# A change to a kernel

A Trainium2 kernel in Tile for eight cores. Each change is traced through the code before it is run; then its result is given, and at the end why.

## The inputs

From the reference program:

~~~python
D_MODEL = 2048
BATCH = 1
SEQ = 256
DEPTH = 1
CHUNK = 64
HEAD_DIM = 64
SWA_HEADS = (D_MODEL // 2) // HEAD_DIM
SWA_KV_HEADS = 2
SWA_GROUP = SWA_HEADS // SWA_KV_HEADS
WINDOW = 128
WINDOW_CHUNKS = WINDOW // CHUNK
BAND = WINDOW_CHUNKS * CHUNK
SB_HEADS = (D_MODEL // 2) // HEAD_DIM
SB_BLOCK = 128
NUM_BUCKETS = 32
MAX_DISTANCE = 128
W_QA = SWA_HEADS * HEAD_DIM
W_KVA = SWA_KV_HEADS * HEAD_DIM
W_SB = SB_HEADS * HEAD_DIM
MIX_WIDTH = W_QA + W_SB
IN_WIDTH = W_QA + 2 * W_KVA + 3 * W_SB
SPLITS = (W_QA, W_QA + W_KVA, W_QA + 2 * W_KVA, W_QA + 2 * W_KVA + W_SB, W_QA + 2 * W_KVA + 2 * W_SB)
D_FF = -(-8 * D_MODEL // (3 * 256)) * 256
N_MOD = 6
EPS = 1e-6
kernel_name = "hybrid_swa_sink_stickbreak_adaln_block"
_drawn_inputs = setup_float32
def setup_float32(seed: int = 0) -> dict:
    key = jax.random.key(0)
    ks = jax.random.split(key, 20)
    f32 = jnp.float32
    nrm = lambda k, shape, s: jax.random.normal(k, shape, f32) * s
    return {
        "x": nrm(ks[0], (BATCH, SEQ, D_MODEL), 1.0),
        "c": nrm(ks[1], (BATCH, D_MODEL), 1.0),
        "w_ada": nrm(ks[2], (DEPTH, D_MODEL, N_MOD * D_MODEL), 0.5 * D_MODEL ** -0.5),
        "b_ada": nrm(ks[3], (DEPTH, N_MOD * D_MODEL), 0.01),
        "g_mix": 1.0 + nrm(ks[4], (DEPTH, D_MODEL), 0.02),
        "w_in": nrm(ks[5], (DEPTH, D_MODEL, IN_WIDTH), D_MODEL ** -0.5),
        "b_in": nrm(ks[6], (DEPTH, IN_WIDTH), 0.02),
        "rel_bias": nrm(ks[7], (NUM_BUCKETS, SWA_HEADS), 0.5),
        "sinks": nrm(ks[8], (DEPTH, SWA_HEADS), 1.0),
        "g_out_a": 1.0 + nrm(ks[9], (DEPTH, W_QA), 0.02),
        "g_out_b": 1.0 + nrm(ks[10], (DEPTH, W_SB), 0.02),
        "w_o": nrm(ks[11], (DEPTH, MIX_WIDTH, D_MODEL), MIX_WIDTH ** -0.5),
        "b_o": nrm(ks[12], (DEPTH, D_MODEL), 0.02),
        "g_ffn": 1.0 + nrm(ks[13], (DEPTH, D_MODEL), 0.02),
        "w_gate": nrm(ks[14], (DEPTH, D_MODEL, D_FF), D_MODEL ** -0.5),
        "w_up": nrm(ks[15], (DEPTH, D_MODEL, D_FF), D_MODEL ** -0.5),
        "w_down": nrm(ks[16], (DEPTH, D_FF, D_MODEL), D_FF ** -0.5),
        "g_final": 1.0 + nrm(ks[17], (D_MODEL,), 0.02),
    }
def setup_float32(seed=0):
    import zlib
    import numpy as np
    out = dict(_drawn_inputs(seed))
    spreads = {}
    factors = {'b_ada': 3.798,
     'g_mix': 8.0,
     'b_in': 3.714,
     'sinks': 8.0,
     'g_out_a': 8.0,
     'g_out_b': 8.0,
     'b_o': 8.0,
     'g_ffn': 8.0,
     'g_final': 2.838}
    for name, (base, spread) in spreads.items():
        noise = np.random.default_rng([zlib.crc32(name.encode()), seed]).standard_normal(out[name].shape)
        drawn = base * np.exp(spread * noise) if base else spread * noise
        out[name] = __import__('jax').numpy.asarray(drawn.astype(out[name].dtype))
    for name, factor in factors.items():
        out[name] = (out[name] * factor).astype(out[name].dtype)
    return out
def setup_inputs():
    return {k: jnp.asarray(v).astype(jnp.bfloat16) for k, v in setup_float32(0).items()}
~~~

## The kernel

This version passes the check below.

~~~python
import math
import numpy as np
import ml_dtypes
import concourse.bass as bass
from concourse import mybir
BF = mybir.dt.bfloat16
F32 = mybir.dt.float32
F16 = mybir.dt.float16
AF = mybir.ActivationFunctionType
OP = mybir.AluOpType
AX = mybir.AxisListType
ALL = ("core_a", "core_b", "hbm")
EPS = 1e-6
def input_shard_spec():
    return {
        "x": (None, None, ALL),
        "g_mix": (None, ALL),
        "w_in": (None, ALL, None),
        "rel_bias": (None, ALL),
        "sinks": (None, ALL),
        "g_out_a": (None, ALL),
        "g_out_b": (None, ALL),
        "w_o": (None, None, ALL),
        "b_o": (None, ALL),
        "g_ffn": (None, ALL),
        "w_gate": (None, None, ALL),
        "w_up": (None, None, ALL),
        "w_down": (None, ALL, None),
        "g_final": (ALL,),
    }
def t5_bucket(rel):
    n = np.abs(rel)
    nf = np.maximum(n, 1).astype(np.float32)
    scale = np.float32(math.log(128 / 8))
    large = 8 + (np.log(nf / np.float32(8)) / scale * np.float32(8)).astype(np.int32)
    large = np.minimum(large, 15)
    return (rel > 0).astype(np.int32) * 16 + np.where(n < 8, n, large)
def build_consts():
    p = np.arange(128)
    c = {}
    c["ident"] = np.eye(128)
    c["ones"] = np.ones((128, 128))
    c["negtri"] = -(p[:, None] > p[None, :]).astype(np.float32)
    c["negones"] = -np.ones((128, 128))
    c["mneg"] = np.where(p[:, None] < p[None, :], 0.0, -30000.0)
    z = np.zeros((128, 136))
    z[p, 7 + (p % 16) * 8] = 1
    c["zsel"] = z
    c["ma"] = (p[:, None] // 8 == p[None, :] // 8).astype(np.float32)
    c["selk"] = ((p[:, None] == p[None, :] % 64) & (p[:, None] < 64)).astype(np.float32)
    rel = np.arange(320) - 191
    er = np.zeros((128, 320))
    bucket = t5_bucket(rel)
    ok = (rel >= -127) & (rel <= 127)
    er[bucket[ok], np.arange(320)[ok]] = 1
    c["er"] = er
    kp = np.arange(-64, 128)
    q = p[:, None]
    valid = np.where(q < 64, kp[None, :] < 64, kp[None, :] >= 0)
    c["smask"] = np.where(valid, 0.0, -1e30)
    off, cols = {}, 0
    for k, v in c.items():
        off[k] = (cols, v.shape[1])
        cols += v.shape[1]
    return np.concatenate([c[k] for k in c], axis=1).astype(ml_dtypes.bfloat16), off
def kernel(tc, ins, outs):
    nc = tc.nc
    G = [list(range(8))]
    cnp, coff = build_consts()
    cdram = nc.inline_tensor(cnp, name="consts")
    ET = mybir.EngineType
    from contextlib import ExitStack
    with ExitStack() as es:
        es.enter_context(tc.manual_schedule())
        sb = es.enter_context(tc.sbuf_pool(name="sb", bufs=1))
        pp = es.enter_context(tc.psum_pool(name="pp", bufs=8))
        dr = es.enter_context(tc.tile_pool(name="dr", bufs=1, space=bass.MemoryType.DRAM))
        sb4 = es.enter_context(tc.sbuf_pool(name="sb4", bufs=5))
        sbs = es.enter_context(tc.sbuf_pool(name="sbs", bufs=3))
        def T(shape, dt, name):
            return sb.tile(shape, dt, name=name)
        def TB(shape, dt, name):
            return sb4.tile(shape, dt, name=name, tag="big")
        def TS(shape, dt, name, tag):
            return sbs.tile(shape, dt, name=name, tag=tag)
        def bank(dt=F32):
            n = 512 if dt == F32 else 1024
            return pp.tile([128, n], dt, name="ps", tag="ps")
        def mm(out, lhsT, rhs, start, stop):
            nc.tensor.matmul(out, lhsT, rhs, start=start, stop=stop, skip_group_check=True)
        cst = T([128, cnp.shape[1]], BF, "cst")
        def C(name, lo=0, hi=None):
            o, n = coff[name]
            return cst[:, o + lo:o + (n if hi is None else hi)]
        ident = C("ident")
        onesb = C("ones")
        x_own = T([128, 2, 256], BF, "x_own")
        ccol = T([128, 16], BF, "ccol")
        ada1 = [TB([128, 4, 2, 256], BF, f"ada1{q}") for q in range(4)]
        sbw = es.enter_context(tc.sbuf_pool(name="sbw", bufs=1))
        w_in = sbw.tile([128, 2, 4352], BF, name="w_in", tag="wA")
        ada2 = sbw.tile([128, 16, 3, 256], BF, name="ada2", tag="wbig")
        adag = T([128, 16, 256], BF, "adag")
        w_o = T([128, 16, 256], BF, "w_o")
        rows1 = T([14, 128], BF, "rows1")
        rows2 = T([9, 128], BF, "rows2")
        vrow = T([1, 192], BF, "vrow")
        relb = T([32, 2], BF, "relb")
        sink = T([128, 2], BF, "sink")
        st1_r = T([128, 8, 2], F32, "st1_r")
        rkv = T([128, 8, 256], F16, "rkv")
        rqa = T([128, 8, 256], F16, "rqa")
        rqs = T([128, 8, 256], F16, "rqs")
        rks = T([128, 8, 256], F16, "rks")
        rvs = T([128, 8, 256], F16, "rvs")
        og = [T([128, 8, 260], BF, f"og{t}") for t in range(2)]
        yg = [T([128, 8, 260], BF, f"yg{t}") for t in range(2)]
        x1r = [T([128, 256], BF, f"x1r{t}") for t in range(2)]
        gr = T([128, 512], BF, "gr")
        rD = [r[:].bitcast(BF).rearrange("p r f -> p (r f)") for r in (rks, rvs)]
        fin = [rqa[:].bitcast(BF), rqs[:].bitcast(BF)]
        recvs = [r[:] for r in (st1_r, rkv, rqa, rqs, rks, rvs, *og, *yg, *x1r, gr)]
        NR = len(recvs)
        cc = es.enter_context(tc.collective(replica_groups=G, shared_outs=recvs, sems=NR + 9))
        sem_iter = iter(cc.sems)
        def bcast(dst, src, **kw):
            sem = next(sem_iter)
            inc = cc.remote_dma_broadcast_einops(dst, src, remote_sem=sem, **kw)
            cc.wait_inc(sem, inc, acquire=[dst])
        def gather(dst, src):
            bcast(dst, src, repeat="R p f -> S p R f")
        def gather_bits(dst, src):
            sem = next(sem_iter)
            I32 = mybir.dt.int32
            inc = cc.remote_dma_broadcast_einops(dst.bitcast(I32), src.bitcast(I32), remote_sem=sem, repeat="R p f -> S p R f")
            cc.wait_inc(sem, inc, acquire=[dst])
        def a2a_tok(dst, src, pat):
            bcast(dst, src, rearrange=pat, sizes={"S": 8})
        spid = nc.sync.partition_id()
        gpid = nc.gpsimd.partition_id()
        nc.scalar.dma_start(out=x_own[:], in_=ins["x"][0].rearrange("(t p) d -> p t d", p=128))
        nc.scalar.dma_start(out=ccol[:], in_=ins["c"][0].rearrange("(p k) -> p k", p=128))
        nc.scalar.dma_start(out=relb[:], in_=ins["rel_bias"][:, :])
        nc.scalar.dma_start(out=cst[:], in_=cdram[:, :])
        nc.scalar.preload_act_table_set("natural_log_exp_and_others")
        warm = T([128, 512], BF, "warm")
        nc.vector.memset(warm[:], 1.0)
        wps = bank()
        def warm_up(n):
            for i in range(n):
                mm(wps[:], warm[:, 0:128], warm[:], True, True)
        warm_up(8)
        qaZ = T([128, 2, 256], F16, "qaZ")
        qsZ = T([128, 2, 256], F16, "qsZ")
        nc.vector.memset(qaZ[:], 0.0)
        nc.vector.memset(qsZ[:], 0.0)
        pn = T([128, 2, 2, 256], F16, "pn")
        nc.vector.memset(pn[:, 1, :, 0:64], 0.0)
        onesf = T([128, 128], F32, "onesf")
        nc.vector.memset(onesf[:], 1.0)
        nhalf = T([128, 2], F32, "nhalf")
        nc.vector.memset(nhalf[:], -0.5)
        epsc = T([128, 1], F32, "epsc")
        nc.vector.memset(epsc[:], EPS)
        st1 = T([128, 2], F32, "st1")
        for t in range(2):
            junk = TS([128, 256], F32, f"junkx{t}", "junk")
            nc.vector.scalar_tensor_tensor(out=junk[:], in0=x_own[:, t, :], scalar=1.0, in1=x_own[:, t, :], op0=OP.mult, op1=OP.mult, accum_out=st1[:, t:t + 1])
        cact = T([128, 16], F16, "cact")
        ce = T([128, 16], F32, "ce")
        nc.scalar.activation(out=ce[:], in_=ccol[:], func=AF.Exp, scale=-1.0)
        nc.vector.tensor_scalar(ce[:], ce[:], 1.0, None, OP.add)
        nc.vector.reciprocal(out=ce[:], in_=ce[:])
        nc.vector.tensor_tensor(out=cact[:], in0=ce[:], in1=ccol[:], op=OP.mult)
        hist = []
        depth = [4]
        SYNC = mybir.DependencyInfo(mybir.DependencyClass.Sync, mybir.DependencyReason.DATA)
        def ld(out, in_):
            i = nc.sync.dma_start(out=out, in_=in_)
            if len(hist) >= depth[0]:
                tc.add_manual_dep(i.ins, hist[-depth[0]].ins.name, SYNC, reason="prefetch depth")
            hist.append(i)
        adav = ins["w_ada"][0].rearrange("(p k) (j c) -> p k j c", p=128, j=6)
        for q in range(4):
            for j in range(2):
                ld(ada1[q][:, :, j, :], adav[:, 4 * q:4 * q + 4, j, bass.ds(spid * 256, 256)])
        relB = T([32, 2, 128], BF, "relB")
        nc.vector.tensor_copy(out=relB[:], in_=relb[:].unsqueeze(2).to_broadcast([32, 2, 128]))
        trow = T([128, 320, 2], BF, "trow")
        for h in range(2):
            ps = bank()
            mm(ps[:, 0:320], relB[:, h, :], C("er")[0:32, :], True, True)
            nc.vector.tensor_copy(out=trow[:, :, h], in_=ps[:, 0:320])
        warm_up(3)
        skew = dr.tile([128 * 640], BF, name="skew")
        nc.sync.dma_start(out=skew[:].rearrange("(p f) -> p f", p=128), in_=trow[:].rearrange("p u h -> p (u h)"))
        winv = ins["w_in"][0].rearrange("(b p) c -> p b c", p=128)
        for lo, hi in ((1280, 2304), (2304, 3328), (1024, 1280), (0, 1024), (3328, 4352)):
            if hi - lo > 256:
                for b in range(2):
                    ld(w_in[:, b, lo:hi], winv[:, b, lo:hi])
            else:
                ld(w_in[:, :, lo:hi], winv[:, :, lo:hi])
            if lo == 1280:
                bsk = T([128, 192, 2], BF, "bsk")
                nc.sync.dma_start(out=bsk[:].rearrange("p k h -> p (k h)"), in_=skew[254:254 + 128 * 638].rearrange("(p f) -> p f", p=128)[:, 0:384])
        def ld_ada2(j):
            for q in range(4):
                ld(ada2[:, 4 * q:4 * q + 4, j, :], adav[:, 4 * q:4 * q + 4, 2 + j, bass.ds(spid * 256, 256)])
        def r2(ap):
            return ap.rearrange("o (b p) -> (o b) p", p=128)
        gq = nc.gpsimd
        badv = ins["b_ada"][0].rearrange("(j c) -> j c", j=6)
        gq.dma_start(out=rows1[0:2, :], in_=r2(ins["g_mix"][:, :]))
        for b in range(2):
            gq.dma_start(out=rows1[2 + 6 * b:8 + 6 * b, :], in_=badv[:, bass.ds(gpid * 256 + 128 * b, 128)])
        gather(st1_r[:], st1[:])
        kv = gpid // 4
        bq = ins["b_in"][0]
        b3 = bq[1280:4352].rearrange("(j c) -> j c", j=3)
        gq.dma_start(out=rows2[0:3, :], in_=b3[:, bass.ds(gpid * 128, 128)])
        gq.dma_start(out=rows2[3:4, :], in_=ins["b_in"][:, bass.ds(gpid * 128, 128)])
        gq.dma_start(out=rows2[4:5, 0:64], in_=ins["b_in"][:, bass.ds(kv * 64 + 1024, 64)])
        gq.dma_start(out=rows2[4:5, 64:128], in_=ins["b_in"][:, bass.ds(kv * 64 + 1024, 64)])
        gq.dma_start(out=vrow[:, 0:64], in_=ins["b_in"][:, bass.ds(kv * 64 + 1152, 64)])
        gq.dma_start(out=vrow[:, 64:192], in_=ins["b_in"][:, bass.ds(gpid * 128 + 3328, 128)])
        gq.dma_start(out=rows2[5:6, :], in_=ins["g_out_a"][:, :])
        gq.dma_start(out=rows2[6:7, :], in_=ins["g_out_b"][:, :])
        gq.dma_start(out=rows2[7:9, :], in_=r2(ins["g_ffn"][:, :]))
        gq.dma_start(out=sink[:], in_=ins["sinks"][:, :].to_broadcast([128, 2]))
        bo_bc = T([128, 256], BF, "bo_bc")
        gsend = T([128, 512], BF, "gsend")
        def late_small():
            gq.dma_start(out=bo_bc[:], in_=ins["b_o"][:, :].to_broadcast([128, 256]))
            gq.dma_start(out=gsend[:, 256:512], in_=ins["g_final"][:].unsqueeze(0).to_broadcast([128, 256]))
        def cast(src, dt, name):
            t = T([128, 128], dt, name)
            nc.vector.tensor_copy(out=t[:], in_=src)
            return t
        ident16 = cast(ident, F16, "ident16")
        negtri16 = cast(C("negtri"), F16, "negtri16")
        negones16 = cast(C("negones"), F16, "negones16")
        identf = cast(ident, F32, "identf")
        maf = cast(C("ma"), F32, "maf")
        def rstd_of(ssq, n, name, w):
            ms = T([128, w], F32, name + "_ms")
            r = T([128, w], F32, name + "_r")
            nc.vector.tensor_scalar(ms[:], ssq, 1.0 / n, EPS, OP.mult, OP.add)
            nc.gpsimd.tensor_tensor(out=r[:], in0=ms[:], in1=nhalf[:, 0:w], op=OP.pow)
            return r
        def rstd_act(ssq, n, name, w):
            r = T([128, w], F32, name + "_r")
            nc.scalar.activation(out=r[:], in_=ssq, func=AF.Ln, scale=1.0 / n, bias=epsc[:, 0:1])
            nc.scalar.activation(out=r[:], in_=r[:], func=AF.Exp, scale=-0.5)
            return r
        def bcast_cols(r, w, name):
            d = TS([128, w, 128], F32, name + "_d", "junk")
            for i in range(w):
                nc.vector.tensor_scalar(d[:, i, :], identf[:], r[:, i:i + 1], None, OP.mult)
            ps = bank()
            mm(ps[:, 0:128 * w], onesf[:], d[:].rearrange("p w f -> p (w f)"), True, True)
            o = T([128, w, 128], F32, name + "_b")
            nc.scalar.copy(out=o[:].rearrange("p w f -> p (w f)"), in_=ps[:, 0:128 * w])
            return o
        ssx = T([128, 2], F32, "ssx")
        nc.vector.tensor_reduce(out=ssx[:], in_=st1_r[:].rearrange("p r s -> p s r"), axis=AX.X, op=OP.add)
        rx = rstd_act(ssx[:], 2048, "rx", 2)
        xn = T([128, 2, 256], F16, "xn")
        for t in range(2):
            nc.vector.tensor_scalar(xn[:, t, :], x_own[:, t, :], rx[:, t:t + 1], None, OP.mult)
        mp1 = bank()
        def mod1(q, j):
            for b in range(2):
                for k in range(4 * q, 4 * q + 4):
                    mm(mp1[:, 2 * j + b:2 * j + b + 1], ada1[q][:, k - 4 * q, j, 128 * b:128 * b + 128], cact[:, k:k + 1], q == 0 and j == 0 and b == 0 and k == 0, k == 15)
        for q in range(2):
            for j in range(2):
                mod1(q, j)
                warm_up(1)
        xnp = bank(F16)
        for t in range(2):
            for b in range(2):
                nc.tensor.transpose(xnp[:, b * 256 + t * 128:b * 256 + t * 128 + 128], xn[:, t, b * 128:b * 128 + 128], ident16[:])
        c1p = bank(BF)
        nc.tensor.transpose(c1p[:, 0:14], rows1[:], ident[0:14, 0:14])
        cv1 = T([128, 14], F32, "cv1")
        nc.vector.tensor_copy(out=cv1[:], in_=c1p[:, 0:14])
        for q in range(2, 4):
            for j in range(2):
                mod1(q, j)
                warm_up(1 if q + j < 4 else 4)
        sh1 = T([128, 2], F32, "sh1")
        A1 = T([128, 2], F32, "A1")
        bad = cv1[:, 2:14].rearrange("p (b j) -> p j b", j=6)
        nc.vector.tensor_tensor(out=sh1[:], in0=mp1[:, 0:2], in1=bad[:, 0, :], op=OP.add)
        nc.vector.tensor_tensor(out=A1[:], in0=mp1[:, 2:4], in1=bad[:, 1, :], op=OP.add)
        nc.vector.scalar_tensor_tensor(out=A1[:], in0=A1[:], scalar=1.0, in1=cv1[:, 0:2], op0=OP.add, op1=OP.mult)
        hT = T([128, 2, 256], F16, "hT")
        for b in range(2):
            nc.vector.tensor_scalar(hT[:, b, :], xnp[:, b * 256:b * 256 + 256], A1[:, b:b + 1], sh1[:, b:b + 1], OP.mult, OP.add)
        bm = T([128, 2, 192], BF, "bm")
        for h in range(2):
            nc.gpsimd.tensor_tensor(out=bm[:, h, :], in0=bsk[:, :, h], in1=C("smask"), op=OP.add)
        ev = [0]
        def evac(out, in_):
            ev[0] += 1
            if ev[0] % 2 == 1:
                return nc.vector.tensor_copy(out=out, in_=in_)
            return nc.scalar.copy(out=out, in_=in_)
        PROJ = {"qa": 0, "qs": 1280, "ks": 2304, "vs": 3328}
        PDST = {"qa": rqa, "qs": rqs, "ks": rks, "vs": rvs}
        stile = {}
        def proj(nm, parts=range(4)):
            base = PROJ[nm]
            if nm not in stile:
                stile[nm] = TB([128, 8, 256], F16, "s" + nm)
            s = stile[nm]
            for i in parts:
                ps = bank()
                for u in range(2):
                    for b in range(2):
                        c0 = base + 128 * (2 * i + u)
                        mm(ps[:, 256 * u:256 * u + 256], w_in[:, b, c0:c0 + 128], hT[:, b, :], u == 0 and b == 0, b == 1)
                last = evac(s[:, 2 * i:2 * i + 2, :].rearrange("p s f -> p (s f)"), ps[:])
            if i == 3:
                bcast(PDST[nm][:], s[:], rearrange="R p S f -> S p R f")
            return last
        proj("qs")
        proj("ks")
        skv = TB([128, 8, 256], F16, "skv")
        kvs = T([128, 2, 256], F16, "kvs")
        wkv = T([128, 2, 2, 128], BF, "wkv")
        for j in range(2):
            nc.vector.tensor_copy(out=wkv[:, :, :, 64 * j:64 * j + 64], in_=w_in[:, :, 1024 + 128 * j:1152 + 128 * j].rearrange("p b (h c) -> p b h c", h=2))
        ps = bank()
        for h in range(2):
            for b in range(2):
                mm(ps[:, 256 * h:256 * h + 256], wkv[:, b, h, :], hT[:, b, :], h == 0 and b == 0, b == 1)
        evac(kvs[:, 0, :], ps[:, 0:256])
        evac(kvs[:, 1, :], ps[:, 256:512])
        for h in range(2):
            nc.vector.tensor_copy(out=skv[:, 4 * h:4 * h + 4, :], in_=kvs[:, h, :].unsqueeze(1).to_broadcast([128, 4, 256]))
        bcast(rkv[:], skv[:], rearrange="R p S f -> S p R f")
        proj("qa")
        gate_ins = proj("vs")
        late_small()
        c2p = bank(BF)
        nc.tensor.transpose(c2p[:, 0:9], rows2[:], ident[0:9, 0:9])
        cv2 = T([128, 9], F32, "cv2")
        nc.vector.tensor_copy(out=cv2[:], in_=c2p[:, 0:9])
        q8 = T([128, 2], F32, "q8")
        for i in range(2):
            nc.vector.tensor_scalar(q8[:, i:i + 1], cv2[:, 3 * i:3 * i + 1], 0.125, None, OP.mult)
        def mod_mm(src):
            ps = bank()
            for b in range(2):
                for k in range(16):
                    mm(ps[:, b:b + 1], src[:, k, 128 * b:128 * b + 128], cact[:, k:k + 1], b == 0 and k == 0, k == 15)
            return ps
        def mod_add(ps, j, name):
            o = T([128, 2], F32, name)
            nc.vector.tensor_tensor(out=o[:], in0=ps[:, 0:2], in1=bad[:, j, :], op=OP.add)
            return o
        def mod_col(src, j, name):
            return mod_add(mod_mm(src), j, name)
        def mod_rows(src, j, name, out):
            ps = mod_mm(src)
            yield
            col = mod_add(ps, j, name + "_c")
            d = TS([128, 2, 128], F32, name + "_d", "junk")
            for b in range(2):
                nc.gpsimd.tensor_scalar(d[:, b, :], identf[:], col[:, b:b + 1], None, OP.mult)
            yield
            ps = bank()
            mm(ps[:, 0:256], onesf[:], d[:].rearrange("p w f -> p (w f)"), True, True)
            nc.scalar.copy(out=out, in_=ps[:, 0:256])
            yield
        def psum_sum(lhsT, r, ps):
            for R in range(8):
                mm(ps[:, 0:256], lhsT, r[:, R, :], R == 0, R == 7)
        def zero_padded_q(dst, r, col):
            ps = bank()
            psum_sum(ident, r, ps)
            nc.vector.tensor_scalar(dst[0:64, 0, :], ps[0:64, 0:256], cv2[0:64, col:col + 1], 0.125, OP.add, OP.mult)
            nc.scalar.activation(out=dst[64:128, 1, :], in_=ps[64:128, 0:256], func=AF.Identity, bias=q8[64:128, col // 3:col // 3 + 1], scale=0.125)
        depth[0] = 3
        after_vs = len(hist)
        ld_ada2(0)
        tc.add_manual_dep(hist[after_vs].ins, gate_ins.ins.name, SYNC, reason="exchanges first")
        wov = ins["w_o"][0].rearrange("(k p) c -> p k c", p=128)
        for q in range(4):
            ld(w_o[:, 4 * q:4 * q + 4, :], wov[:, 4 * q:4 * q + 4, :])
        zero_padded_q(qsZ, rqs, 0)
        ps = bank()
        psum_sum(ident, rks, ps)
        ksT = T([128, 256], F16, "ksT")
        nc.vector.tensor_scalar(ksT[:], ps[:, 0:256], cv2[:, 1:2], None, OP.add)
        ps = bank()
        psum_sum(C("selk"), rkv, ps)
        kkT = T([128, 256], F16, "kkT")
        nc.scalar.activation(out=kkT[:], in_=ps[:, 0:256], func=AF.Identity, bias=cv2[:, 4:5])
        az, zs, ls, sp = [], [], [], []
        def logits(t):
            nb = t + 1
            z = bank()
            for h in range(2):
                for kb in range(nb):
                    o = (h * nb + kb) * 128
                    mm(z[:, o:o + 128], ksT[:, 128 * kb:128 * kb + 128], qsZ[:, h, 128 * t:128 * t + 128], h == 0 and kb == 0, kb < t)
                    if kb == t:
                        mm(z[:, o:o + 128], ident, C("mneg"), False, True)
            az.append(T([128, 256 * nb], F32, f"az{t}"))
            zs.append(z)
        def log_abs(t):
            e, z, n = az[t], zs[t], 256 * (t + 1)
            nc.scalar.activation(out=e[:], in_=z[:, 0:n], func=AF.Abs)
        def log_soft(t):
            e = az[t]
            nc.scalar.activation(out=e[:], in_=e[:], func=AF.Exp, scale=-1.0)
            nc.scalar.activation(out=e[:], in_=e[:], func=AF.Ln, bias=1.0)
        def softplus(t):
            n = 256 * (t + 1)
            w = T([128, n], F16, f"sp{t}")
            nc.vector.scalar_tensor_tensor(out=w[:], in0=zs[t][:, 0:n], scalar=0.0, in1=az[t][:], op0=OP.max, op1=OP.add)
            u = T([128, n], F16, f"ls{t}")
            nc.vector.scalar_tensor_tensor(out=u[:], in0=zs[t][:, 0:n], scalar=0.0, in1=az[t][:], op0=OP.min, op1=OP.subtract)
            sp.append(w)
            ls.append(u)
        logits(0)
        log_abs(0)
        log_soft(0)
        zero_padded_q(qaZ, rqa, 3)
        softplus(0)
        logits(1)
        log_abs(1)
        at = [None, None]
        def stick(t):
            nb = t + 1
            n = 256 * nb
            spv = sp[t][:].rearrange("p (h b f) -> p h b f", h=2, b=nb)
            ps = bank()
            mm(ps[:, 0:n], ident16[:], ls[t][:], True, False)
            for h in range(2):
                for kb in range(nb):
                    o = (h * nb + kb) * 128
                    mm(ps[:, o:o + 128], negtri16[:], spv[:, h, kb, :], False, kb == t)
                    if kb < t:
                        mm(ps[:, o:o + 128], negones16[:], spv[:, h, t, :], False, True)
            a = T([128, n], F16, f"a{t}")
            nc.scalar.activation(out=a[:], in_=ps[:, 0:n], func=AF.Exp)
            at[t] = a[:].rearrange("p (h b f) -> p h b f", h=2, b=nb)
        negsink = T([128, 2], F32, "negsink")
        nc.vector.tensor_scalar(negsink[:], sink[:], -1.0, None, OP.mult)
        sinkf = T([128, 2], F32, "sinkf")
        nc.vector.tensor_copy(out=sinkf[:], in_=sink[:])
        soft = [None, None]
        WIN = ((128, 0, 64), (192, 64, 0))
        lps = [None, None]
        def win_logits(t):
            nk, k0, c0 = WIN[t]
            lp = lps[t] = bank()
            for h in range(2):
                o = lp[:, 256 * h:256 * h + nk]
                mm(o, qaZ[:, h, 128 * t:128 * t + 128], kkT[:, k0:k0 + nk], h == 0, False)
            for h in range(2):
                mm(lp[:, 256 * h:256 * h + nk], ident, bm[:, h, c0:192], False, True)
        def win_soft(t):
            nk, k0, c0 = WIN[t]
            lv = lps[t][:].rearrange("p (h k) -> p h k", h=2)[:, :, 0:nk]
            mx = T([128, 2], F32, f"mx{t}")
            nc.vector.tensor_reduce(out=mx[:], in_=lv, axis=AX.X, op=OP.max)
            yield
            nm = T([128, 2], F32, f"nm{t}")
            nc.vector.scalar_tensor_tensor(out=nm[:], in0=mx[:], scalar=-1.0, in1=negsink[:], op0=OP.mult, op1=OP.min)
            den = T([128, 2], F32, f"den{t}")
            es_ = T([128, 2], F32, f"es{t}")
            pf = T([128, 2, 192], F16, f"pf{t}")
            for h in range(2):
                nc.scalar.activation(out=pf[:, h, 0:nk], in_=lv[:, h, :], func=AF.Exp, bias=nm[:, h:h + 1], accum_out=den[:, h:h + 1])
            sd = T([128, 2], F32, f"sd{t}")
            nc.vector.tensor_tensor(out=sd[:], in0=sinkf[:], in1=nm[:], op=OP.add)
            nc.scalar.activation(out=es_[:], in_=sd[:], func=AF.Exp)
            soft[t] = (den, es_, pf)
            yield
        def normalize(t):
            nk, k0, c0 = WIN[t]
            den, es_, pf = soft[t]
            rd = T([128, 2], F32, f"rd{t}")
            nc.vector.tensor_tensor(out=rd[:], in0=den[:], in1=es_[:], op=OP.add)
            nc.vector.reciprocal(out=rd[:], in_=rd[:])
            nc.vector.tensor_scalar(pn[:, t, 0, k0:k0 + nk], pf[:, 0, 0:nk], rd[:, 0:1], None, OP.mult)
            nc.vector.tensor_scalar(pn[:, t, 1, k0:k0 + nk], pf[:, 1, 0:nk], rd[:, 1:2], None, OP.mult)
        vps = [None, None]
        vv = [None, None]
        def v_sum(tt):
            ps = vps[tt] = bank()
            for R in range(8):
                mm(ps[:, 0:64], rkv[:, R, 128 * tt:128 * tt + 128], ident[:, 64:128], R == 0, False)
            for R in range(8):
                mm(ps[:, 64:192], rvs[:, R, 128 * tt:128 * tt + 128], ident, False, False)
            mm(ps[:, 0:192], onesb[0:1, :], vrow[:], False, True)
        def v_copy(tt):
            vv[tt] = T([128, 192], F16, f"vv{tt}")
            nc.vector.tensor_copy(out=vv[tt][:], in_=vps[tt][:, 0:192])
        win_logits(0)
        for _ in win_soft(0):
            pass
        stick(0)
        win_logits(1)
        v_sum(0)
        v_sum(1)
        v_copy(0)
        normalize(0)
        log_soft(1)
        osend = [T([128, 260], BF, f"osend{t}") for t in range(2)]
        sqs = {}
        gout = T([128, 2, 128], F32, "gout")
        for w in range(2):
            nc.gpsimd.tensor_copy(out=gout[:, w, :], in_=cv2[:, 5 + w:6 + w].to_broadcast([128, 128]))
        def probs_t(t):
            nb = t + 1
            tp = bank(F16)
            for h in range(2):
                for kb in range(nb):
                    o = (h * nb + kb) * 128
                    nc.tensor.transpose(tp[:, o:o + 128], pn[:, t, h, 128 * kb:128 * kb + 128], ident16[:])
            pT = T([128, 2, nb, 128], F16, f"pT{t}")
            nc.vector.tensor_copy(out=pT[:].rearrange("p h b f -> p (h b f)"), in_=tp[:, 0:256 * nb])
            return pT
        vsl = lambda kb, h: vv[kb][:, 64 + 64 * h:128 + 64 * h]
        val = lambda kb, h: vv[kb][:, 0:64]
        def attn_v(t, w1, w0):
            nb = t + 1
            ps = bank()
            for which, v, w in ((1, vsl, w1), (0, val, w0)):
                o = 128 * which
                for h in range(2):
                    for kb in range(nb):
                        mm(ps[64 * h:64 * h + 64, o:o + 128], v(kb, h), w[:, h, kb, :], which == 1 and kb == 0, kb == nb - 1)
            sq = sqs[t] = T([128, 256], BF, f"sq{t}")
            nc.scalar.activation(out=sq[:], in_=ps[:, 0:256], func=AF.Square)
            nc.vector.tensor_tensor(out=osend[t][:, 0:256], in0=ps[:, 0:256], in1=gout[:].rearrange("p w f -> p (w f)"), op=OP.mult)
        def o_send(t):
            stp = lps[t][:, 510:512]
            for w in (1, 0):
                mm(stp[:, w:w + 1], sqs[t][:, 128 * w:128 * w + 128], onesb[:, 0:1], False, True)
            i = nc.vector.tensor_copy(out=osend[t][:, 256:260].bitcast(F32), in_=stp)
            gather_bits(og[t][:], osend[t][:])
            return i
        gt1 = T([128, 256], F16, "gt1")
        pT0 = probs_t(0)
        soft1 = win_soft(1)
        next(soft1)
        attn_v(0, at[0], pT0)
        send0 = o_send(0)
        next(soft1)
        gt1_fill = mod_rows(ada2[:, :, 0, :], 2, "gt1", gt1[:])
        next(gt1_fill)
        warm_up(2)
        softplus(1)
        next(gt1_fill)
        stick(1)
        warm_up(2)
        normalize(1)
        v_copy(1)
        pT1 = probs_t(1)
        attn_v(1, at[1], pT1)
        o_send(1)
        next(gt1_fill)
        gated = len(hist)
        ld_ada2(2)
        tc.add_manual_dep(hist[gated + 1].ins, send0.ins.name, SYNC, reason="exchanges first")
        ld_ada2(1)
        gv = ins["w_gate"][0].rearrange("(k p) c -> p k c", p=128)
        uv = ins["w_up"][0].rearrange("(k p) c -> p k c", p=128)
        wgu = []
        depth[0] = 4
        for c, (lo, n, tag, kq) in enumerate(((0, 256, "wA", 4), (256, 448, "wB", 2))):
            wc = sbw.tile([128, 16, 2 * n], BF, name=f"wgu{c}", tag=tag)
            for q in range(16 // kq):
                for v, o in ((gv, 0), (uv, n)):
                    ld(wc[:, kq * q:kq * q + kq, o:o + n], v[:, kq * q:kq * q + kq, lo:lo + n])
            wgu.append(wc)
        wrem = sbw.tile([128, 16, 128], BF, name="wrem", tag="wrem")
        def wgu_block(k, j, g):
            if j < 2:
                return wgu[0][:, k, 256 * g + 128 * j:256 * g + 128 * j + 128]
            if j < 5:
                return wgu[1][:, k, 448 * g + 128 * (j - 2):448 * g + 128 * (j - 2) + 128]
            return wrem[:, k, :]
        wd = sbw.tile([128, 6, 2048], BF, name="wd", tag="wbig")
        dv = ins["w_down"][0]
        depth[0] = 4
        for j in range(6):
            if j == 3:
                for q in range(4):
                    ld(adag[:, 4 * q:4 * q + 4, :], adav[:, 4 * q:4 * q + 4, 5, bass.ds(spid * 256, 256)])
            P = 128 if j < 5 else 64
            for u in range(2):
                ld(wd[0:P, j, 1024 * u:1024 * u + 1024], dv[128 * j:128 * j + P, 1024 * u:1024 * u + 1024])
        xb = TB([128, 2, 256], F16, "xb")
        gbo = T([128, 256], F32, "gbo")
        nc.gpsimd.tensor_tensor(out=gbo[:], in0=gt1[:], in1=bo_bc[:], op=OP.mult)
        for t in range(2):
            nc.gpsimd.tensor_tensor(out=xb[:, t, :], in0=gbo[:], in1=x_own[:, t, :], op=OP.add)
        ysend = [T([128, 260], BF, f"ysend{t}") for t in range(2)]
        for b in range(2):
            nc.gpsimd.memset(ysend[0][:, 129 * b + 128:129 * b + 129], 0.0)
        x1t, wps_o = [], []
        def wo_mm(t):
            wp = bank()
            for w in range(2):
                for R in range(8):
                    mm(wp[:, 256 * w:256 * w + 256], og[t][:, R, 128 * w:128 * w + 128], w_o[:, 8 * w + R, :], w == 0 and R == 0, R == 7)
            wps_o.append(wp)
        ros = []
        def wo_stats(t):
            so = T([128, 2], F32, f"so{t}")
            nc.vector.tensor_reduce(out=so[:], in_=og[t][:, :, 256:260].bitcast(F32).rearrange("p r s -> p s r"), axis=AX.X, op=OP.add)
            ros.append(rstd_act(so[:], 1024, f"ro{t}", 2))
        def wo_evac(t):
            wp, ro = wps_o[t], ros[t]
            ta = TS([128, 256], F16, f"ta{t}", "junk")
            nc.scalar.mul(out=ta[:], in_=wp[:, 0:256], mul=ro[:, 0:1])
            nc.vector.scalar_tensor_tensor(out=ta[:], in0=wp[:, 256:512], scalar=ro[:, 1:2], in1=ta[:], op0=OP.mult, op1=OP.add)
            nc.vector.tensor_tensor(out=ta[:], in0=ta[:], in1=gt1[:], op=OP.mult)
            x1 = T([128, 256], BF, f"x1_{t}")
            nc.vector.tensor_tensor(out=x1[:], in0=ta[:], in1=xb[:, t, :], op=OP.add)
            jk = TS([128, 256], F32, f"jq{t}", "junk")
            nc.scalar.activation(out=jk[:], in_=x1[:], func=AF.Square, accum_out=ysend[t][:, 258:260].bitcast(F32))
            x1t.append(x1)
        def y_send(t):
            x1 = x1t[t]
            tp = bank(BF)
            for b in range(2):
                nc.tensor.transpose(tp[:, 128 * b:128 * b + 128], x1[:, 128 * b:128 * b + 128], ident)
            nc.vector.tensor_scalar(ysend[t][:, 0:128], tp[:, 0:128], A2[:, 0:1], None, OP.mult)
            nc.vector.tensor_scalar(ysend[t][:, 129:257], tp[:, 128:256], A2[:, 1:2], None, OP.mult)
            gather_bits(yg[t][:], ysend[t][:])
        wo_mm(0)
        wo_stats(0)
        a2p = mod_mm(ada2[:, :, 2, :])
        wo_mm(1)
        wo_evac(0)
        A2 = mod_add(a2p, 4, "A2")
        nc.vector.scalar_tensor_tensor(out=A2[:], in0=A2[:], scalar=1.0, in1=cv2[:, 7:9], op0=OP.add, op1=OP.mult)
        wo_stats(1)
        y_send(0)
        warm_up(3)
        sh2p = mod_mm(ada2[:, :, 1, :])
        warm_up(2)
        wo_evac(1)
        sh2 = mod_add(sh2p, 3, "sh2")
        for b in range(2):
            nc.gpsimd.tensor_copy(out=ysend[1][:, 129 * b + 128:129 * b + 129], in_=sh2[:, b:b + 1])
        y_send(1)
        warm_up(4)
        nc.scalar.preload_act_table_set("silu_and_others")
        for t in range(2):
            a2a_tok(x1r[t][:], x1t[t][:], "R (S a) f -> S (a R) f")
        bias = T([128, 6, 2], F32, "bias")
        fT = [T([128, 6, 128], BF, f"fT{t}") for t in range(2)]
        for t in range(2):
            nc.gpsimd.memset(fT[t][64:128, 5, :], 0.0)
        gub = {}
        def gu_mm(t, j, ks):
            w = 128 + t
            if (t, j) not in gub:
                gub[t, j] = bank()
            ps = gub[t, j]
            for g in range(2 if j < 5 else 1):
                for k in ks:
                    mm(ps[:, 256 * g:256 * g + w], wgu_block(k, j, g), yg[t][:, k // 2, 129 * (k % 2):129 * (k % 2) + w], g == 0 and k == 0, k == 15)
        def token_scale(t):
            sy = T([128, 1], F32, f"sy{t}")
            nc.vector.tensor_reduce(out=sy[:], in_=yg[t][:, :, 258:260].bitcast(F32).rearrange("p r s -> p s r"), axis=AX.X, op=OP.add)
            return bcast_cols(rstd_of(sy[:], 2048, f"rf{t}", 1), 1, f"rs{t}")[:, 0, :]
        pend = []
        def gu_flush(n):
            while len(pend) > n:
                t, j, P, gu = pend.pop(0)
                nc.vector.scalar_tensor_tensor(out=fT[t][0:P, j, :], in0=gu[0:P, 1, :], scalar=bias[0:P, j, 1:2], in1=gu[0:P, 0, :], op0=OP.add, op1=OP.mult)
        def gu_evac(t, j):
            ps = gub[t, j]
            if t == 1:
                if j < 5:
                    nc.scalar.copy(out=bias[:, j, :], in_=ps[:].rearrange("p (g f) -> p g f", g=2)[:, :, 128])
                else:
                    nc.scalar.copy(out=bias[:, j, 0:1], in_=ps[:, 128:129])
                    nc.scalar.copy(out=bias[0:64, j, 1:2], in_=ps[64:128, 128:129])
            r = rs[t]
            gu = TS([128, 2, 128], F32, f"gu{t}{j}", "gu")
            if j < 5:
                P = 128
                nc.vector.tensor_tensor(out=gu[:], in0=ps[:].rearrange("p (g f) -> p g f", g=2)[:, :, 0:128], in1=r.unsqueeze(1).to_broadcast([128, 2, 128]), op=OP.mult)
            else:
                P = 64
                nc.vector.tensor_tensor(out=gu[0:64, 0, :], in0=ps[0:64, 0:128], in1=r[0:64, :], op=OP.mult)
                nc.vector.tensor_tensor(out=gu[0:64, 1, :], in0=ps[64:128, 0:128], in1=r[64:128, :], op=OP.mult)
            nc.scalar.activation(out=gu[0:P, 0, :], in_=gu[0:P, 0, :], func=AF.Silu, bias=bias[0:P, j, 0:1])
            pend.append((t, j, P, gu))
            gu_flush(1)
        rs = [None, None]
        for q in range(4):
            for j in (0, 1):
                gu_mm(0, j, range(4 * q, 4 * q + 4))
        rs[0] = token_scale(0)
        for j in (0, 1):
            gu_mm(1, j, range(0, 8))
            if j == 0:
                rs[1] = token_scale(1)
            gu_mm(1, j, range(8, 16))
            for t in (1, 0):
                gu_evac(t, j)
        for q in range(8):
            for g in range(2):
                nc.gpsimd.tensor_copy(out=wrem[:, 2 * q:2 * q + 2, 64 * g:64 * g + 64], in_=wgu[1][:, 2 * q:2 * q + 2, 448 * g + 384:448 * g + 448])
        nc.gpsimd.memset(wd[64:128, 5, :], 0.0)
        for q in range(6):
            for t in range(2):
                for j in range(2, 6):
                    gu_mm(t, j, (2 * q, 2 * q + 1))
        gt2_fill = mod_rows(adag, 5, "gt2", gsend[:, 0:256])
        for t in (1, 0):
            for j in range(2, 6):
                gu_mm(t, j, range(12, 16))
                gu_evac(t, j)
            if t == 1:
                next(gt2_fill)
        gu_flush(0)
        next(gt2_fill)
        nc.scalar.preload_act_table_set("natural_log_exp_and_others")
        pD = {t: TB([128, 2048], BF, f"pD{t}") for t in (1, 0)}
        def down(t, n, pieces, mid=None):
            ps = bank()
            for j in range(6):
                mm(ps[:], fT[t][:, j, :], wd[:, j, 512 * n:512 * n + 512], j == 0, j == 5)
                if mid and j == 2:
                    mid()
            for u in range(pieces):
                w = 512 // pieces
                evac(pD[t][:, 512 * n + w * u:512 * n + w * u + w], ps[:, w * u:w * u + w])
        def d_send(t, lo, hi):
            c = slice(512 * lo, 512 * hi)
            a2a_tok(rD[t][:, c], pD[t][:, c], "R (S a) f -> S (R a) f")
        def d_sum(t):
            ps = bank()
            for o in range(8):
                mm(ps[:, 0:256], C("zsel", 7 - o, 135 - o), rD[t][:, 256 * o:256 * o + 256], o == 0, o == 7)
            x2 = T([128, 256], F32, f"x2_{t}")
            nc.vector.tensor_tensor(out=x2[:], in0=ps[:, 0:256], in1=gr[:, 0:256], op=OP.mult)
            nc.vector.tensor_tensor(out=x2[:], in0=x2[:], in1=x1r[t][:], op=OP.add)
            jk = TS([128, 256], F32, f"jk{t}", "junk")
            s2 = T([128, 1], F32, f"s2_{t}")
            nc.vector.scalar_tensor_tensor(out=jk[:], in0=x2[:], scalar=1.0, in1=x2[:], op0=OP.mult, op1=OP.mult, accum_out=s2[:])
            return x2, s2
        def d_rstd(t, s2):
            ps = bank()
            mm(ps[:, 0:1], maf[:], s2[:], True, True)
            return rstd_act(ps[:, 0:1], 2048, f"r2_{t}", 1)
        def d_out(t, x2, r, parts):
            fo = T([128, 256], BF, f"fo{t}")
            nc.vector.scalar_tensor_tensor(out=fo[:], in0=x2[:], scalar=r[:, 0:1], in1=gr[:, 256:512], op0=OP.mult, op1=OP.mult)
            w = 128 // parts
            for u in range(parts):
                p = slice(w * u, w * u + w)
                gather(fin[t][p], fo[p])
            for u in range(parts):
                p = slice(w * u, w * u + w)
                (nc.sync, nc.scalar)[u].dma_start(
                    out=outs[0][0][128 * t:128 * t + 128, :].rearrange("(S a) (o f) -> (a o) S f", S=8, o=8)[p],
                    in_=fin[t][p],
                )
        for n in range(4):
            down(1, n, 2 if n == 3 else 1)
            if n == 0:
                next(gt2_fill)
                a2a_tok(gr[:], gsend[:], "R (S a) f -> S (a R) f")
            if n:
                d_send(1, 0 if n == 1 else n, n + 1)
        one = {}
        def sum_one():
            one["x2"], one["s2"] = d_sum(1)
        def rstd_one():
            one["r"] = d_rstd(1, one["s2"])
        down(0, 0, 1)
        down(0, 1, 1, sum_one)
        d_send(0, 0, 2)
        down(0, 2, 1, rstd_one)
        d_out(1, one["x2"], one["r"], 1)
        d_send(0, 2, 3)
        down(0, 3, 2)
        d_send(0, 3, 4)
        x2, s2 = d_sum(0)
        d_out(0, x2, d_rstd(0, s2), 2)
~~~

## The check

Each version is built for the chip and then run in the instruction-level simulator with its race detector on. The run must end, and the outputs must be finite and agree with the reference within bounds. A version can fail by a data race, a semaphore race, a deadlock, NaN or inf, wrong values, a read of memory that it has not written, or a refusal by the build. The simulator fills memory that was never written with NaN and refuses most reads of bytes that still belong to an earlier tile. Tile gives a tile its slot at its first write; tiles of one tag take their slots in the order in which the code first writes them, while other ready work may be reordered; a deadlock over slots is found when the kernel is built.

## Change 1, to the kernel above

~~~diff
--- before.py
+++ after.py
@@ -116,12 +116,13 @@
         og = [T([128, 8, 260], BF, f"og{t}") for t in range(2)]
         yg = [T([128, 8, 260], BF, f"yg{t}") for t in range(2)]
         x1r = [T([128, 256], BF, f"x1r{t}") for t in range(2)]
-        gr = T([128, 512], BF, "gr")
+        gr = T([128, 256], BF, "gr")
+        gt2a = T([128, 8, 256], BF, "gt2a")
         rD = [r[:].bitcast(BF).rearrange("p r f -> p (r f)") for r in (rks, rvs)]
         fin = [rqa[:].bitcast(BF), rqs[:].bitcast(BF)]
-        recvs = [r[:] for r in (st1_r, rkv, rqa, rqs, rks, rvs, *og, *yg, *x1r, gr)]
+        recvs = [r[:] for r in (st1_r, rkv, rqa, rqs, rks, rvs, *og, *yg, *x1r, gr, gt2a)]
         NR = len(recvs)
-        cc = es.enter_context(tc.collective(replica_groups=G, shared_outs=recvs, sems=NR + 9))
+        cc = es.enter_context(tc.collective(replica_groups=G, shared_outs=recvs, sems=NR + 12))
         sem_iter = iter(cc.sems)
         def bcast(dst, src, **kw):
             sem = next(sem_iter)
@@ -229,10 +230,11 @@
         gq.dma_start(out=rows2[7:9, :], in_=r2(ins["g_ffn"][:, :]))
         gq.dma_start(out=sink[:], in_=ins["sinks"][:, :].to_broadcast([128, 2]))
         bo_bc = T([128, 256], BF, "bo_bc")
-        gsend = T([128, 512], BF, "gsend")
+        gsend = T([128, 256], BF, "gsend")
+        gt2 = T([128, 256], BF, "gt2")
         def late_small():
             gq.dma_start(out=bo_bc[:], in_=ins["b_o"][:, :].to_broadcast([128, 256]))
-            gq.dma_start(out=gsend[:, 256:512], in_=ins["g_final"][:].unsqueeze(0).to_broadcast([128, 256]))
+            gq.dma_start(out=gsend[:], in_=ins["g_final"][:].unsqueeze(0).to_broadcast([128, 256]))
         def cast(src, dt, name):
             t = T([128, 128], dt, name)
             nc.vector.tensor_copy(out=t[:], in_=src)
@@ -591,12 +593,11 @@
         wd = sbw.tile([128, 6, 2048], BF, name="wd", tag="wbig")
         dv = ins["w_down"][0]
         depth[0] = 4
-        for j in range(6):
-            if j == 3:
-                for q in range(4):
-                    ld(adag[:, 4 * q:4 * q + 4, :], adav[:, 4 * q:4 * q + 4, 5, bass.ds(spid * 256, 256)])
-            P = 128 if j < 5 else 64
-            for u in range(2):
+        for q in range(4):
+            ld(adag[:, 4 * q:4 * q + 4, :], adav[:, 4 * q:4 * q + 4, 5, bass.ds(spid * 256, 256)])
+        for u in range(2):
+            for j in range(6):
+                P = 128 if j < 5 else 64
                 ld(wd[0:P, j, 1024 * u:1024 * u + 1024], dv[128 * j:128 * j + P, 1024 * u:1024 * u + 1024])
         xb = TB([128, 2, 256], F16, "xb")
         gbo = T([128, 256], F32, "gbo")
@@ -658,6 +659,7 @@
         nc.scalar.preload_act_table_set("silu_and_others")
         for t in range(2):
             a2a_tok(x1r[t][:], x1t[t][:], "R (S a) f -> S (a R) f")
+        a2a_tok(gr[:], gsend[:], "R (S a) f -> S (a R) f")
         bias = T([128, 6, 2], F32, "bias")
         fT = [T([128, 6, 128], BF, f"fT{t}") for t in range(2)]
         for t in range(2):
@@ -720,62 +722,62 @@
             for t in range(2):
                 for j in range(2, 6):
                     gu_mm(t, j, (2 * q, 2 * q + 1))
-        gt2_fill = mod_rows(adag, 5, "gt2", gsend[:, 0:256])
+        gt2_fill = mod_rows(adag, 5, "gt2", gt2[:])
+        next(gt2_fill)
+        next(gt2_fill)
         for t in (1, 0):
             for j in range(2, 6):
                 gu_mm(t, j, range(12, 16))
                 gu_evac(t, j)
-            if t == 1:
-                next(gt2_fill)
+                if t == 1 and j == 5:
+                    next(gt2_fill)
+                    gather(gt2a[:], gt2[:])
         gu_flush(0)
-        next(gt2_fill)
         nc.scalar.preload_act_table_set("natural_log_exp_and_others")
         pD = {t: TB([128, 2048], BF, f"pD{t}") for t in (1, 0)}
         def down(t, n, pieces, mid=None):
-            ps = bank()
-            for j in range(6):
-                mm(ps[:], fT[t][:, j, :], wd[:, j, 512 * n:512 * n + 512], j == 0, j == 5)
-                if mid and j == 2:
-                    mid()
+            w = 512 // pieces
             for u in range(pieces):
-                w = 512 // pieces
-                evac(pD[t][:, 512 * n + w * u:512 * n + w * u + w], ps[:, w * u:w * u + w])
+                c = slice(512 * n + w * u, 512 * n + w * u + w)
+                ps = bank()
+                for j in range(6):
+                    mm(ps[:, 0:w], fT[t][:, j, :], wd[:, j, c], j == 0, j == 5)
+                    if mid and j == 1:
+                        mid()
+                nc.vector.tensor_tensor(out=pD[t][:, c], in0=ps[:, 0:w], in1=gt2a[:].rearrange("p r f -> p (r f)")[:, c], op=OP.mult)
         def d_send(t, lo, hi):
             c = slice(512 * lo, 512 * hi)
             a2a_tok(rD[t][:, c], pD[t][:, c], "R (S a) f -> S (R a) f")
         def d_sum(t):
             ps = bank()
+            mm(ps[:, 0:256], ident, x1r[t][:], True, False)
             for o in range(8):
-                mm(ps[:, 0:256], C("zsel", 7 - o, 135 - o), rD[t][:, 256 * o:256 * o + 256], o == 0, o == 7)
-            x2 = T([128, 256], F32, f"x2_{t}")
-            nc.vector.tensor_tensor(out=x2[:], in0=ps[:, 0:256], in1=gr[:, 0:256], op=OP.mult)
-            nc.vector.tensor_tensor(out=x2[:], in0=x2[:], in1=x1r[t][:], op=OP.add)
+                mm(ps[:, 0:256], C("zsel", 7 - o, 135 - o), rD[t][:, 256 * o:256 * o + 256], False, o == 7)
             jk = TS([128, 256], F32, f"jk{t}", "junk")
             s2 = T([128, 1], F32, f"s2_{t}")
-            nc.vector.scalar_tensor_tensor(out=jk[:], in0=x2[:], scalar=1.0, in1=x2[:], op0=OP.mult, op1=OP.mult, accum_out=s2[:])
-            return x2, s2
+            nc.scalar.activation(out=jk[:], in_=ps[:, 0:256], func=AF.Square, accum_out=s2[:])
+            return ps[:, 0:256], s2
         def d_rstd(t, s2):
             ps = bank()
             mm(ps[:, 0:1], maf[:], s2[:], True, True)
             return rstd_act(ps[:, 0:1], 2048, f"r2_{t}", 1)
         def d_out(t, x2, r, parts):
             fo = T([128, 256], BF, f"fo{t}")
-            nc.vector.scalar_tensor_tensor(out=fo[:], in0=x2[:], scalar=r[:, 0:1], in1=gr[:, 256:512], op0=OP.mult, op1=OP.mult)
+            nc.vector.scalar_tensor_tensor(out=fo[:], in0=x2, scalar=r[:, 0:1], in1=gr[:], op0=OP.mult, op1=OP.mult)
             w = 128 // parts
             for u in range(parts):
                 p = slice(w * u, w * u + w)
                 gather(fin[t][p], fo[p])
             for u in range(parts):
                 p = slice(w * u, w * u + w)
-                (nc.sync, nc.scalar)[u].dma_start(
+                (nc.sync, nc.scalar)[u % 2].dma_start(
                     out=outs[0][0][128 * t:128 * t + 128, :].rearrange("(S a) (o f) -> (a o) S f", S=8, o=8)[p],
                     in_=fin[t][p],
                 )
         for n in range(4):
             down(1, n, 2 if n == 3 else 1)
             if n == 0:
-                next(gt2_fill)
-                a2a_tok(gr[:], gsend[:], "R (S a) f -> S (a R) f")
+                pass
             if n:
                 d_send(1, 0 if n == 1 else n, n + 1)
         one = {}
@@ -792,4 +794,4 @@
         down(0, 3, 2)
         d_send(0, 3, 4)
         x2, s2 = d_sum(0)
-        d_out(0, x2, d_rstd(0, s2), 2)
+        d_out(0, x2, d_rstd(0, s2), 4)
~~~

### Trace

1. Hunks in order.
 - Receive buffers: `gr` shrinks to 256 columns; `gt2a` [128, 8, 256] BF is added to `recvs`; sems become `NR + 12`.
 - `gsend` shrinks to 256 columns; `gt2` [128, 256] is added; the `g_final` load fills all of `gsend`.
 - Loads: `adag` goes ahead of all `wd` loads; the `wd` loops swap, with `u` outer.
 - The `gr` exchange moves to just after the `x1r` exchanges.
 - `gt2_fill` writes `gt2`. Its first two `next` calls move ahead of the final `(12..15)` passes; the third goes to t=1, j=5, followed by `gather(gt2a[:], gt2[:])`.
 - `down`: one bank per piece, and evacuation multiplies by `gt2a`.
 - `d_sum`: an identity matmul adds `x1r`; the result stays in PSUM; ScalarE squares it.
 - `d_out`: `fo` reads PSUM; the last call uses 4 parts; queues alternate by `u % 2`.

2. Semaphores: does the iterator run out? `recvs` now has 6 + 2 + 2 + 2 + 1 + 1 = 14 entries, so 26 are made. Draws: 1 for st1, 5 projections, 2 `og`, 2 `yg`, 2 `x1r`, 1 `gr`, 1 `gt2a`, 3 + 3 `d_send`, 1 + 4 in `d_out`, giving 25. One stays unused and no semaphore is drawn twice, so `next(sem_iter)` never fails. The earlier count was 13 + 9 = 22 with 22 draws. Nothing printed shows a check on a leftover.

3. SBUF space, per partition.
 - Growth: gr −512, gt2a +4096, gsend −512, gt2 +512, the two `x2` tiles −2048. Net +1536 bytes.
 - Main items: sbw 17408 + 24576 + 28672 + 4096 = 74752; big 5 × 4096 = 20480; sbs 6 × 1024 = 6144; five exchange tiles 20480; og and yg 16640; adag and w_o 16384; cst 3088.
 - These come to 157968. The remaining medium tiles add roughly 47 KB and the small padded ones under 2 KB, giving about 206400 before the change and about 208000 after.
 - The Trainium skill's SBUF page gives about 208 KiB usable. The total sits about 5000 bytes below that, so the growth fits on this estimate.

4. Loads. `adag` has its own slot and no earlier tile, so loading it sooner waits only on the prefetch-depth edges. `wd` takes `wbig` after `ada2`, whose last reader is `mod_mm(ada2[:, :, 1, :])`; that matmul precedes everything that needs `wd`. With `u` outer, j=5 still writes partitions 0:64 and `nc.gpsimd.memset(wd[64:128, 5, :], 0.0)` writes the rest. All 6 × 2048 columns are covered.

5. The `gr` exchange: is `gsend` filled? `late_small()` runs after `proj("vs")` and writes all 256 columns, well before the new call site. `gr` is read only in `d_out`, so its `acquire=[dst]` wait comes first. This is ordered.

6. The moved `gt2_fill`: does PSUM have room? The pool is `psum_pool(name="pp", bufs=8)`, and every `bank()` uses tag "ps". Live banks at that point:
 - `wps` was last used by `warm_up(4)` after `y_send(1)`, so it can be released.
 - `(0,0),(0,1),(1,0),(1,1)` were evacuated by `gu_evac` in the j = 0, 1 loop. The `bcast_cols` banks were read by their scalar copies.
 - The loop `for q in range(6): for t in range(2): for j in range(2, 6)` makes `gub[t, j]` at q=0. That is 2 × 4 = 8 tiles: (0,2) to (0,5), then (1,2) to (1,5).
 - Trips q=1 through q=5 add to the same eight banks, up to k=11. None is evacuated.
 So all eight slots are held when the loop ends, by groups that are still open.

7. The next statement is now `next(gt2_fill)`, which enters `mod_rows` and runs `ps = mod_mm(src)`. There `ps = bank()` is the ninth tile of the tag, first written by the k=0 matmul into `ps[:, b:b + 1]`. It needs a released slot.

8. Which instruction frees one? The earliest release is that of `gub[1, 2]`, whose last reader is in `gu_evac(1, 2)`. That evacuation needs `gu_mm(1, 2, range(12, 16))` for its k=15 contribution. Both are written after the two `next` calls. The other seven banks have the same form: each still lacks k = 12..15 and its evacuation, all later in the code.

9. Can TensorE take those later matmuls first? `es.enter_context(tc.manual_schedule())` is in force, so the written order is taken as the issue order. The Trainium skill's TensorE page states that matmuls start and complete in program order, with only weight loads pulled ahead. So the blocked `mod_mm` stands in front of `gu_mm(1, 2, range(12, 16))` on TensorE. The cycle is: `mod_mm` waits for a bank, the bank waits for `gu_evac`, `gu_evac` waits for `gu_mm`, and `gu_mm` waits behind `mod_mm`.

10. Was this present before? The removed lines put the first `next(gt2_fill)` under `if t == 1` after the j loop, when banks (1,2) to (1,5) had been evacuated. Only four were then held, so a slot existed. The move removes exactly that margin. The only escape would be a scheduler that lifts the later `gu_mm` work over the stuck matmul; the manual ordering leaves little ground for expecting it.

11. Remaining places.
 - `gt2a` after the gather holds rank R's 256 columns at R × 256 + f, matching `pD` columns 512n + c. Multiplying each partial by the gate before the cross-core sum is linear, so values agree up to rounding.
 - `down` with 2 pieces writes `ps[:, 0:256]`, and `mid` is passed only with one piece.
 - `d_sum`: the identity matmul with `start=True` clears the bank's bits and writes 256 columns on all quadrants, so the eight `zsel` matmuls accumulate.
 - `d_out` has one PSUM input, `x2`; `r` and `gr` are in SBUF, which is legal for VectorE.
 - Four parts cover partitions 0:32 up to 96:128, each with its own semaphore, and `u % 2` alternates two queues.

12. Weighing. Arithmetic, semaphores, space and the tail all hold. The ninth "ps" tile is requested while eight open accumulations hold every bank and can finish only through later TensorE work. This does not depend on timing, and it is met when the slots are assigned at build. The forecast is a deadlock over PSUM slots.

Verdict before the run: it deadlocks (chance of passing: 9 in 100).

### Result

The version deadlocked.

~~~text
concourse.bass_interp.DeadlockException: Deadlock detected!
Tile ps_1359 (needed by I-1360, InstMatmult from kernel.py::90) is waiting for a slot of tag 'ps' (without tag= or offset=, a tile's tag is its name) of pool 'pp' (bufs=8); all of that tag's slots are held by ps_1183, ps_1188, ps_1193, ps_1198, ps_1201, ps_1206, ps_1211, ps_1216.
If the tiles on a line above must be live at the same time, raise bufs= for their tag or give some of them another tag.
Core 0, ins I-1361, InstMatmult from kernel.py::90 deadlocked waiting for instruction I-1360, InstMatmult from kernel.py::90 to start in instruction I-1361
Core 0, ins I-1362, InstMatmult from kernel.py::90 deadlocked waiting for instruction I-1361, InstMatmult from kernel.py::90 to start in instruction I-1362
Core 0, ins I-1370, InstMatmult from kernel.py::90 deadlocked waiting for instruction I-1369, InstMatmult from concourse/kernels/
~~~

## Trying a fix

Steps 6 to 9 found this fault: `ps_1359`, needed by I-1360, is the `mod_mm` bank; the eight holders `ps_1183` to `ps_1216` are the open `gub` banks. A repair must request it after `gu_evac(1, 2)`. The message is cut after I-1369.

~~~diff
--- before.py
+++ after.py
@@ -724,12 +724,11 @@
                     gu_mm(t, j, (2 * q, 2 * q + 1))
         gt2_fill = mod_rows(adag, 5, "gt2", gt2[:])
-        next(gt2_fill)
-        next(gt2_fill)
         for t in (1, 0):
             for j in range(2, 6):
                 gu_mm(t, j, range(12, 16))
                 gu_evac(t, j)
+                if t == 1 and j != 4:
+                    next(gt2_fill)
                 if t == 1 and j == 5:
-                    next(gt2_fill)
                     gather(gt2a[:], gt2[:])
         gu_flush(0)
~~~

After `gu_evac(1, 2)` seven `gub` banks remain, so `mod_mm` takes the eighth. No other bank is asked for before j=5, when four `gub` banks remain and `mod_add` has released the gate's. The generator still advances three times before the gather. The four-part output sends, the new receive buffer and the tight space total may hide another fault, but their ordering and arithmetic look sound, so passing is likely. Chance of passing: 84 in 100.

The patched version passed the check.

The run confirms that asking for the gate's bank after `gu_evac(1, 2)` frees the build, and that the early gather and the four-part tail pass with it; the patched version was not run on a chip. The patch cures the fault and gives up the gate's place ahead of t=1, j=2's last pass. "A repair must request it after `gu_evac(1, 2)`" is too strong: by the code, both early `next` calls could also stand before the `for q in range(6)` loop, where the second call's `mod_add` releases the gate's bank without any later matmul; that placement was not run.

## Why change 1 failed

The deciding rule is the check's own: a tile gets its slot at its first write, and when all slots of its tag are held, that write waits for a release. The release may not depend on work queued behind that write; here `manual_schedule()` keeps the matmuls in the written order. Before the change, `next(gt2_fill)` came after t=1's four `gu_evac`, so four slots were free.

On a chip. The build stops while the instructions are being ordered, so no program exists and nothing reaches a chip.

The trace in hindsight. Steps 6 to 9 decided it, and they hold. The recount agrees: 14 receive buffers, 26 semaphores, 25 draws, 1536 bytes net growth, 157968 bytes of main items. Step 9 rested on a reading of `manual_schedule()`, whose code is not printed; the deadlock settles that nothing lifted the later `gu_mm` past the blocked matmul. Step 3 rested on an estimate for the smaller tiles. The patched version keeps every SBUF tile of the change, so its pass settles the space doubt, and step 11's other places passed with it.

To carry over. When a call that takes a new PSUM tile is moved ahead of evacuations, count the tiles of that tag still open at the new place against `bufs`. If they hold every slot, check that the next release does not depend on matmuls written after the call.
